# A change to a kernel

A Trainium2 kernel in raw Bass. Each change is traced through the code before it is run; then its result is given, and at the end why.

## The inputs

From the reference program:

~~~python
D_MODEL = 1024
BATCH = 1
SEQ = 256
DEPTH = 2
N_A_LAYERS = DEPTH // 2
N_B_LAYERS = DEPTH - N_A_LAYERS
CHUNK = 128
A_EXPAND = 2
A_WIDTH = A_EXPAND * D_MODEL
A_GROUPS = 16
A_GROUP_DIM = A_WIDTH // A_GROUPS
HEAD_DIM = 64
N_Q_HEADS = D_MODEL // HEAD_DIM
N_KV_HEADS = max(1, N_Q_HEADS // 8)
Q_PER_KV = N_Q_HEADS // N_KV_HEADS
B_WIDTH = N_Q_HEADS * HEAD_DIM
KV_WIDTH = N_KV_HEADS * HEAD_DIM
WINDOW = 128
ROPE_THETA = 10000.0
EPS = 1e-5
DEPTH_2 = 1
N_HEADS_NA = 8
N_HEADS_DIL = 8
D_NA = N_HEADS_NA * HEAD_DIM
D_DIL = N_HEADS_DIL * HEAD_DIM
D_MIX = D_NA + D_DIL
GRID_W = 64
NA_ROWS_MAX = 8
NA_COLS = 16
DIL_CONFIGS = ((128, 1), (512, 4), (2048, 16))
Q_BLOCK = 128
PEER_HEADS = 8
PEER_NKEYS = 128
PEER_N = PEER_NKEYS * PEER_NKEYS
PEER_DKEY = 256
PEER_TOPK = 16
PEER_TOKEN_BLOCK = 128
EPS_2 = 1e-6
_drawn_inputs = setup_inputs
def setup_inputs(seed=0):
    out = dict(first_inputs(seed))
    for name, value in second_inputs(seed + 1).items():
        if name != "x":
            out[name + "_2"] = value
    return out
def setup_inputs(seed=0):
    import zlib
    import numpy as np
    out = dict(_drawn_inputs(seed))
    spreads = {}
    factors = {'a_norm_g': 2.884,
     'a_ln_g': 7.664,
     'a_ln_b': 7.675,
     'a_bs': 3.901,
     'kv_norm_g': 5.844,
     'b_kv': 2.689,
     'b_norm_g': 5.599,
     'b_bq': 6.683,
     'b_sinks': 2.951,
     'norm1_g_2': 3.843,
     'na_rpb_2': 2.723,
     'out_norm_na_g_2': 60.495,
     'out_norm_dil_g_2': 57.524,
     'final_g_2': 22.632,
     'norm2_g_2': 15.012}
    for name, (base, spread) in spreads.items():
        noise = np.random.default_rng([zlib.crc32(name.encode()), seed]).standard_normal(out[name].shape)
        drawn = base * np.exp(spread * noise) if base else spread * noise
        out[name] = __import__('jax').numpy.asarray(drawn.astype(out[name].dtype))
    for name, factor in factors.items():
        out[name] = (out[name] * factor).astype(out[name].dtype)
    return out
~~~

## The kernel

This version passes the check below. Parts that the changes do not touch are left out, as marked.

~~~python
from contextlib import ExitStack
import numpy as np
import concourse.bass as bass
from concourse import mybir
F32 = mybir.dt.float32
F32R = mybir.dt.float32r
U32 = mybir.dt.uint32
ALU = mybir.AluOpType
ACT = mybir.ActivationFunctionType
AX_X = mybir.AxisListType.X
P = 128
T = 256
NT = T // P
D = 1024
KC = D // P
CW = KC * P
AW = 2048
AG = AW // P
HD = 64
NPAIR = 8
NMOD = 6 * D // P
NK = 128
PH = 8
TOPK = 16
# ... lines 25 to 27 left out
RING = 4
C_V, C_UG = 0, AG
C_AOUT = C_UG + 2 * AG
C_KV = C_AOUT + 2 * KC
C_QG = C_KV + 2
C_BOUT = C_QG + 2 * NPAIR
C_V2 = C_BOUT + KC
# ... lines 35 to 41 stand in the diff
LATE = NK - EARLY
NCHUNK = C_UV + 2 * LATE
assert C_WQ % RING == 2 and EARLY % RING == 0 and C_UV % RING == 2
V_AG, V_KG, V_BG, V_BQ, V_BK, V_N1, V_N2 = 0, 8, 16, 24, 32, 33, 41
V_ADAB, V_OG = 49, 49 + NMOD
V_FG = V_OG + 8
NVEC = V_FG + 8
ROWS = [TOPK // (a + 1) for a in range(TOPK)]
STARTS = [sum(ROWS[:a]) for a in range(TOPK)]
NCAND = sum(ROWS)
class Chain:
    def __init__(self, eng, sem):
        self.eng, self.sem, self.n = eng, sem, 0
    def mark(self, ins):
        self.n += 1
        ins.then_inc(self.sem, 1)
        return self.n
    def after(self, n):
        self.eng.wait_ge(self.sem, n)
    def __call__(self, ins):
        self.after(self.mark(ins))
def up(c, g=None, per=1):
    return c if g is None else g * per + c
def tiles(view, c, g=None, per=1, width=1):
    if g is None:
        return view[:, c:c + width]
    n = view.shape[1] // per * per
    grouped = view[:, 0:n].rearrange("p (g j) n -> p g j n", j=per)
    return grouped[:, bass.ds(g + c // per, 1), c % per:c % per + width].rearrange("p a j n -> p (a j) n")
def column(view, c, g=None, per=1):
    if g is None:
        return view[:, c:c + 1]
    n = view.shape[1] // per * per
    return view[:, 0:n].rearrange("p (g j) -> p g j", j=per)[:, bass.ds(g + c // per, 1), c % per]
def two_block_kernel(nc, stream, xT, vecs, cI, cB, rows, wsT, adaT, att_bias, skT, spill, out):
    with ExitStack() as ctx:
        def sb(name, shape, dt=F32):
            return ctx.enter_context(nc.sbuf_tensor(name, shape, dt))
        def sem(name):
            return ctx.enter_context(nc.semaphore(name))
        raw = sb("raw", [P, RING, CW])
        WH = sb("WH", [P, RING, CW], F32R)
        WL = sb("WL", [P, RING, CW], F32R)
        X1H = sb("X1H", [P, KC, T], F32R)
        X1L = sb("X1L", [P, KC, T], F32R)
        idio = sb("idio", [P, 2 * P])
        ident, iota = idio[:, 0:P], idio[:, P:2 * P]
        ones = sb("ones", [P, P])
        vec = sb("vec", [P, NVEC])
        small = sb("small", [P, 168])
        tmp = [sb(f"tmp{i}", [P, T]) for i in range(6)]
# ... lines 93 to 108 stand in the diff
            return nc.alloc_sbuf_tensor_at(name, shape, dt, offset=base + off)
        x = at("x", 0, [P, KC, T])
        uR = at("uR", 8, [P, 2, T])
        X2H = at("X2H", 8, [P, KC, T], F32R)
        X2L = at("X2L", 16, [P, KC, T], F32R)
# ... lines 114 to 143 left out
        on = at("on", 95, [P, NT, P])
        t3 = at("t3", 96, [P, 2, T])
        gr2 = at("gr2", 98, [P, 2, T])
        th = at("th", 100, [P, 2, T])
        F = at("F", 68, [P, KC, T])
# ... lines 149 to 155 stand in the diff
        i16 = at("i16", 74, [P, NT, 2 * PH, TOPK])
        cand = at("cand", 76, [P, NT * PH, NCAND])
        cid = at("cid", 79.5, [P, NT * PH, NCAND])
        best = at("best", 83, [P, NT * PH, TOPK])
        pos = at("pos", 84, [P, NT * PH, TOPK], U32)
        posf = at("posf", 85, [P, NT * PH, TOPK])
        sid = at("sid", 86, [P, NT * PH, TOPK])
        i1 = at("i1", 87, [P, NT * PH, TOPK])
        i2 = at("i2", 88, [P, NT * PH, TOPK])
        sk = at("sk", 99, [P, 2, NK])
        sc2 = at("sc2", 90, [P, NT, NK])
        ix8 = at("ix8", 91, [P, NT, TOPK], U32)
        g2b = at("g2b", 92, [P, D])
        diags = at("diags", 100, [P, KC, P])
        zsum = at("zsum", 91.5, [P, NT * PH])
        posi = at("posi", 104, [P, NT * PH, TOPK], U32)
# ... lines 172 to 187 left out
        ps = ctx.enter_context(nc.psum_tensor("ps", [P, 8, 512], F32))
        raw_in = [sem(f"raw_in{i}") for i in range(RING)]
        h_done, l_done, chunk_done = sem("h_done"), sem("l_done"), sem("chunk_done")
        x_in, c_in, a_in, b_in, sk_in = sem("x_in"), sem("c_in"), sem("a_in"), sem("b_in"), sem("sk_in")
        ada_in = [sem(f"ada_in{i}") for i in range(2)]
        bias_in = [sem(f"bias_in{i}") for i in range(2)]
        ada_used = sem("ada_used")
        dve_link, act_link = sem("dve_link"), sem("act_link")
        sum_ready, psn_ready, m_ready, root_ready, r_ready = (
            sem("sum_ready"), sem("psn_ready"), sem("m_ready"), sem("root_ready"), sem("r_ready"))
        rt_ready, rtok_ready = sem("rt_ready"), sem("rtok_ready")
        ones_ready, cb_ready = sem("ones_ready"), sem("cb_ready")
        sq_ready, sacc_done, x_ready = sem("sq_ready"), sem("sacc_done"), sem("x_ready")
        xg_ready, xh_ready, xl_ready = sem("xg_ready"), sem("xh_ready"), sem("xl_ready")
        yf_ready, yh_ready, yl_ready = sem("yf_ready"), sem("yh_ready"), sem("yl_ready")
        v_out, st_done = sem("v_out"), sem("st_done")
        ln_m, ln_root, xhat_ready = sem("ln_m"), sem("ln_root"), sem("xhat_ready")
        ws_ready, vs_ready, sv_mm = sem("ws_ready"), sem("vs_ready"), sem("sv_mm")
        ur_ready, th_ready = sem("ur_ready"), sem("th_ready")
        gr_ready, sg_ready, svb_ready = sem("gr_ready"), sem("sg_ready"), sem("svb_ready")
        k_ready, v_ready = sem("k_ready"), sem("v_ready")
        qb_ready, rope_mm, rope_s, rope_c, q_ready = (
            sem("qb_ready"), sem("rope_mm"), sem("rope_s"), sem("rope_c"), sem("q_ready"))
        s_mm, s_ready, mx_ready, negm_ready, dsk_ready = (
            sem("s_mm"), sem("s_ready"), sem("mx_ready"), sem("negm_ready"), sem("dsk_ready"))
        p_ready, es_ready, den_ready, rc_ready = sem("p_ready"), sem("es_ready"), sem("den_ready"), sem("rc_ready")
        pt_mm, pt_ready, o_mm, on_ready, ot_mm, ot_done = (
            sem("pt_mm"), sem("pt_ready"), sem("o_mm"), sem("on_ready"), sem("ot_mm"), sem("ot_done"))
        gate_ready = sem("gate_ready")
        qt_ready, sc_mm, sc_ready, sc_used = sem("qt_ready"), sem("sc_mm"), sem("sc_ready"), sem("sc_used")
        tr_mm, spill_done = sem("tr_mm"), sem("spill_done")
# ... lines 219 to 225 stand in the diff
            sem("gelu_ready"), sem("w_ready"), sem("wh_ready"), sem("wl_ready"))
        fin_in, fy_ready, fsum_ready, out_ready, out_done = (
            sem("fin_in"), sem("fy_ready"), sem("fsum_ready"), sem("out_ready"), sem("out_done"))
        ada_sum, ln_r, t_ready, mxs_ready, mt_ready = (
            sem("ada_sum"), sem("ln_r"), sem("t_ready"), sem("mxs_ready"), sem("mt_ready"))
        vg_ready, mg_ready, acc_clear, diag_ready = (
            sem("vg_ready"), sem("mg_ready"), sem("acc_clear"), sem("diag_ready"))
        block = ctx.enter_context(nc.Block())
        @block.sync
        def _(sp):
            def load(c, g=None, group=None, j=0):
                if g is not None or c >= RING:
                    sp.wait_ge(l_done, up(c - RING + 1, g, RING))
                slot = c % RING
                if g is None:
                    sp.dma_start(raw[:, slot, :], stream[c]).then_inc(raw_in[slot], 16)
                else:
                    sp.dma_start(raw[:, slot:slot + 1, :], group[j][:, bass.ds(g, 1), :]).then_inc(raw_in[slot], 16)
# ... lines 244 to 261 left out
            for k, loads in enumerate(later):
                for j in range(RING):
                    load(RING * (k + 1) + j)
                    if j == 1:
                        for dst, src, done in loads:
                            sp.dma_start(dst, src).then_inc(done, 16)
            first = len(later) + 1
            rounds = NCHUNK // RING
            cs = groups(RING * first, rounds - first)
            with sp.Fori(0, rounds - first) as g:
                for j in range(RING):
                    load(RING * first + j, g, cs, j)
            for c in range(RING * rounds, NCHUNK):
                load(c)
            sp.wait_ge(w_ready, LATE)
# ... lines 277 to 283 left out
            sp.wait_ge(out_done, 16 * NT)
        def fours(eng, n, step):
            for j in range(4):
                step(j)
# ... lines 288 to 305 stand in the diff
            ada_pairs = adaT.rearrange("(g j) p n -> j p g n", j=2)
            bias_pairs = att_bias.rearrange("(g j) p n -> j p g n", j=2)
            def load_ada(n, g=None):
                act.wait_ge(ada_used, up(n - 1, g, 2))
                src = adaT[n:n + 1].rearrange("a p n -> p a n") if g is None else ada_pairs[n % 2][:, bass.ds(g + n // 2, 1), :]
                act.dma_start(ada[:, n % 2:n % 2 + 1, :], src).then_inc(ada_in[n % 2], 16)
            def load_bias(m, g=None):
                act.wait_ge(s_ready, up(8 + m - 1, g, 2))
                src = att_bias[m:m + 1].rearrange("a p n -> p a n") if g is None else bias_pairs[m % 2][:, bass.ds(g + m // 2, 1), :]
                act.dma_start(bias[:, m % 2:m % 2 + 1, :], src).then_inc(bias_in[m % 2], 16)
            def hi(c, g=None):
                slot = c % RING
                act.wait_ge(raw_in[slot], up((c // RING + 1) * 16, g, 16))
                if g is not None or c >= RING:
                    act.wait_ge(chunk_done, up(c - RING + 1, g, RING))
                act.activation(WH[:, slot, :], raw[:, slot, :], ACT.Copy).then_inc(h_done, 1)
# ... lines 322 to 326 left out
            for kc in range(KC):
                act.wait_ge(xg_ready, kc + 1)
                act.activation(X1H[:, kc, :], xg0[:, kc, :], ACT.Copy).then_inc(xh_ready, 1)
# ... lines 330 to 334 left out
            def v_step(q, g=None):
                if g is not None or q >= 1:
                    hi(2 * q + 3, g)
                act.wait_ge(chunk_done, up(2 * q + 2, g, 4))
# ... lines 339 to 355 left out
            act.activation(small[:, 166:167], vec[:, 0:1], ACT.Silu).then_inc(act_link, 1)
            def y_high(n, g=None):
                act.wait_ge(yf_ready, up(n + 1, g, 2))
                act.activation(tiles(YH, n, g, 2), tmp[4 + n % 2][:, :].unsqueeze(1), ACT.Copy).then_inc(yh_ready, 1)
# ... lines 360 to 373 left out
            def sq_gained(n, g=None):
                act.wait_ge(x_ready, up(8 + n + 1, g, 4))
                act.wait_ge(sacc_done, up(8 + 2 * n - 1, g, 8))
                act.activation(tmp[4][:, :].unsqueeze(1), tiles(x, n, g, 4), ACT.Square).then_inc(sq_ready, 1)
                act.wait_ge(sacc_done, up(8 + 2 * n, g, 8))
                act.activation(tmp[3][:, :].unsqueeze(1), tiles(x, n, g, 4), ACT.Square,
                               scale=column(vec[:, V_FG:V_FG + 8], n, g, 4)).then_inc(sq_ready, 1)
            def sq_tile(k, src, ready, value, n, g, per):
# ... lines 382 to 384 left out
                act.activation(tmp[4][:, :].unsqueeze(1), tiles(src, n, g, per), ACT.Square).then_inc(sq_ready, 1)
            def aout_after(n, g=None):
                for i, XH in enumerate((X1H, X2H)):
                    act.wait_ge(xg_ready, up(KC + 2 * n + i + 1, g, 4))
                    act.activation(tiles(XH, n, g, 2), tmp[2 * i + n % 2][:, :].unsqueeze(1),
                                   ACT.Copy).then_inc(xh_ready, 1)
# ... lines 391 to 418 left out
            def pt_out(p, g):
# ... lines 420 to 422 left out
                for h in range(2):
                    act.activation(pT[:, h, :, :].rearrange("p k t -> p (k t)"), ps[:, 6 + h, :],
                                   ACT.Copy).then_inc(pt_ready, 1)
            def swa_step(m, g=None):
# ... lines 427 to 429 left out
                if g is not None or m >= 3:
                    act.wait_ge(yf_ready, up(AG + m - 2, g, 2))
                    act.activation(tiles(YH, m - 3, g, 2), tmp[4 + (m + 1) % 2][:, :].unsqueeze(1),
                                   ACT.Copy).then_inc(yh_ready, 1)
# ... lines 434 to 464 left out
            def x1_high(n0):
                for kc in range(KC):
                    act.wait_ge(xg_ready, n0 + kc + 1)
                    act.activation(X1H[:, kc, :], F[:, kc, :], ACT.Copy).then_inc(xh_ready, 1)
# ... lines 469 to 473 left out
            def v2_step(q, g):
                hi(C_V2 + 2 * q + 3, g)
                act.wait_ge(chunk_done, up(C_V2 + 2 * q + 2, g, 4))
                for t in range(NT):
                    act.activation(tiles(vC[:, t, :].rearrange("p (q n) -> p q n", n=T), q, g, 2),
                                   ps[:, q % 2 * 2 + t:q % 2 * 2 + t + 1, 0:T], ACT.Copy).then_inc(v_out, 1)
# ... lines 480 to 483 left out
            def mix_step(m, g=None):
                if m < 8:
                    hi(C_QK + 2 * m + 3, g)
                    act.wait_ge(chunk_done, up(C_QK + 2 * m + 1, g, 4))
                    act.wait_ge(s_mm, up(8 + m - 1, g, 2))
                    act.activation(qs[:, m % 2, :], ps[:, m % 2, 0:T], ACT.Copy).then_inc(qt_ready, 1)
# ... lines 490 to 501 left out
            def norm_high(k):
                for n in range(4 * k, 4 * k + 4):
                    act.wait_ge(yf_ready, AG + 8 + n + 1)
                    act.activation(YH[:, n, :], FY[:, n, :], ACT.Copy).then_inc(yh_ready, 1)
# ... lines 506 to 511 left out
            def cout_step(n, g=None):
                hi(C_COUT + 3 + n, g)
# ... lines 514 to 517 left out
            with act.Fori(1, 2) as g:
# ... lines 519 to 524 left out
            act.wait_ge(act_link, 1)
            link.n = 1
            for i in range(4):
                link(act.activation(xtok[:, i // 2, i % 2 * 512:i % 2 * 512 + 512], ps[:, 4 + i, :], ACT.Copy))
            act.dma_start(spill[:, 0:NT * D], xtok[:, :, :].rearrange("p t n -> p (t n)")).then_inc(spill_done, 16)
            act.wait_ge(tr_mm, 2)
# ... lines 531 to 547 stand in the diff
                for n in range(4):
                    wq_step(n, g)
# ... lines 550 to 585 stand in the diff
                act.wait_ge(chunk_done, C_UV + 1 if g is None and i == 0 else up(C_UV + 2 * i, g, 4))
                if g is not None or i >= 2:
                    act.wait_ge(wl_ready, up(EARLY + i - 1, g, 2))
                act.activation(tmp[i % 2][:, :], ps[:, i % 2, 0:T], ACT.Gelu).then_inc(gelu_ready, 1)
            def w_high(i, g=None):
                act.wait_ge(w_ready, up(i + 1, g, 2))
                act.wait_ge(chunk_done, up(C_UV + 2 * i - 1, g, 4))
                act.activation(wvH[:, i % 2, :], tmp[2 + i % 2][:, :], ACT.Copy).then_inc(wh_ready, 1)
            hi(C_UV + 3)
            gelu(0)
            w_high(0)
            hi(C_UV + 4)
            hi(C_UV + 5)
            def column_step(i, g=None):
                gelu(i, g)
                w_high(i, g)
                hi(C_UV + 4 + 2 * i, g)
# ... lines 603 to 618 left out
        def _(dve):
            link = Chain(dve, dve_link)
            def lo(c, g=None):
                slot = c % RING
                dve.wait_ge(h_done, up(c + 1, g, RING))
                if g is not None or c >= RING:
                    dve.wait_ge(chunk_done, up(c - RING + 1, g, RING))
                dve.tensor_tensor(WL[:, slot, :], raw[:, slot, :], WH[:, slot, :].bitcast(F32),
                                  ALU.subtract).then_inc(l_done, 1)
            def ada_tile(n, g=None):
# ... lines 629 to 634 left out
                dve.tensor_copy(column(modT, n, g, 2), st2).then_inc(ada_used, 1)
# ... lines 636 to 658 left out
            for kc in range(KC):
                dve.wait_ge(xh_ready, kc + 1)
                dve.tensor_tensor(X1L[:, kc, :], xg0[:, kc, :], X1H[:, kc, :].bitcast(F32),
                                  ALU.subtract).then_inc(xl_ready, 1)
# ... lines 663 to 666 left out
            def v_step(q, g=None):
# ... lines 668 to 673 left out
                for t in range(NT):
                    dve.wait_ge(v_out, up(2 * q + t + 1, g, 4))
                    dve.bn_stats(tiles(vst[:, t, :, :], q, g, 2),
                                 tiles(V[:, t, :].rearrange("p (q n) -> p q n", n=T), q, g, 2)).then_inc(st_done, 1)
# ... lines 678 to 690 left out
            for t in range(NT):
                dve.tensor_scalar(V[:, t, :], V[:, t, :], mv[:, 2 * t:2 * t + 1], rstd[:, t:t + 1],
                                  ALU.subtract, ALU.mult).then_inc(xhat_ready, 1)
            def y_low(n, count, src, g, per):
                dve.wait_ge(yh_ready, up(count + 1, g, per))
                dve.tensor_tensor(tiles(YL, n, g, per), src, tiles(YH, n, g, per).bitcast(F32),
                                  ALU.subtract).then_inc(yl_ready, 1)
            def ug_step(n, g=None):
                lo(C_UG + 3 + 2 * n, g)
                dve.wait_ge(chunk_done, up(C_UG + 1 + 2 * n, g, 4))
# ... lines 701 to 704 left out
                dve.wait_ge(chunk_done, up(C_UG + 2 + 2 * n, g, 4))
                dve.tensor_tensor(tmp[n % 2][:, :], ps[:, 2 + n % 2, 0:T], R[:, 0, :], ALU.mult).then_inc(gr_ready, 1)
                dve.wait_ge(sv_mm, up(n + 1, g, 2))
                dve.tensor_tensor(tmp[2 + n % 2][:, :].rearrange("p (c t) -> p c t", c=NT),
                                  ps[:, 4 + n % 2, 0:T].rearrange("p (c t) -> p c t", c=NT),
                                  tiles(bsb, n, g, 2).broadcast_to([P, NT, P]), ALU.add).then_inc(svb_ready, 1)
# ... lines 711 to 719 left out
            def x_low(XL, XH, n, count, src, g, per, cper):
                dve.wait_ge(xh_ready, up(count + 1, g, cper))
                dve.tensor_tensor(tiles(XL, n, g, per), src, tiles(XH, n, g, per).bitcast(F32),
                                  ALU.subtract).then_inc(xl_ready, 1)
# ... lines 724 to 726 left out
            def aout_step(n, g=None):
                lo(C_AOUT + 3 + 2 * n, g)
                lo(C_AOUT + 4 + 2 * n, g)
                dve.wait_ge(chunk_done, up(C_AOUT + 2 + 2 * n, g, 4))
# ... lines 731 to 734 left out
                for i, gain in enumerate((V_KG, V_BG)):
                    dve.tensor_scalar(tmp[2 * i + n % 2][:, :].unsqueeze(1), tiles(x, n, g, 2),
                                      column(vec[:, gain:gain + 8], n, g, 2), None, ALU.mult).then_inc(xg_ready, 1)
# ... lines 738 to 763 left out
            dve.wait_ge(chunk_done, C_KV + 1)
# ... lines 765 to 769 left out
            dve.wait_ge(chunk_done, C_KV + 2)
# ... lines 771 to 774 left out
            def soft_in(p, g, sinks):
# ... lines 776 to 785 left out
                ins = dve.scalar_tensor_tensor(out=s[:, :, :].rearrange("p (h t) k -> p h (t k)", h=2),
                                               in0=ps[:, 4:6, :], scalar=HD ** -0.5, in1=b,
                                               op0=ALU.mult, op1=ALU.add)
                ins.then_inc(s_ready, 1)
# ... lines 790 to 792 left out
                if sinks:
                    sink = tiles(sinkb, p, g, 2)
                    dve.tensor_tensor(mx.unsqueeze(1), mx.unsqueeze(1), sink, ALU.max).then_inc(mxs_ready, 1)
# ... lines 796 to 798 left out
                if sinks:
                    dve.tensor_tensor(dsk.unsqueeze(1), negm.unsqueeze(1), sink, ALU.add).then_inc(dsk_ready, 1)
# ... lines 801 to 818 left out
            def swa_step(m, g=None):
# ... lines 820 to 828 left out
                if m < 8:
                    dve.wait_ge(chunk_done, up(C_QG + 1 + 2 * m, g, 4))
# ... lines 831 to 843 left out
                if m < 8:
                    dve.wait_ge(chunk_done, up(C_QG + 2 + 2 * m, g, 4))
# ... lines 846 to 861 left out
            def bout_step(n, g):
                lo(C_BOUT + 3 + n, g)
                dve.wait_ge(chunk_done, up(C_BOUT + n + 1, g, 4))
# ... lines 865 to 877 left out
            def modulated(k, gains, shifts):
# ... lines 879 to 886 left out
                for kc in range(KC):
                    dve.wait_ge(xh_ready, (3 + k) * KC + kc + 1)
                    dve.tensor_tensor(X1L[:, kc, :], F[:, kc, :], X1H[:, kc, :].bitcast(F32),
                                      ALU.subtract).then_inc(xl_ready, 1)
# ... lines 891 to 897 left out
            def mix_step(m, g=None):
                if m < 8:
                    lo(C_QK + 2 * m + 3, g)
                if g is not None or m >= 3:
                    dve.wait_ge(ot_mm, up(8 + m - 2, g, 2))
                    dve.tensor_copy(tiles(oT, m - 3, g, 2), ps[:, 2 + m % 2:3 + m % 2, T:2 * T]).then_inc(ot_done, 1)
# ... lines 904 to 907 left out
                if m < 8:
                    lo(C_QK + 2 * m + 4, g)
                    dve.wait_ge(chunk_done, up(C_QK + 2 * m + 2, g, 4))
# ... lines 911 to 936 left out
            def cout_step(n, g):
                lo(C_COUT + 3 + n, g)
                dve.wait_ge(chunk_done, up(C_COUT + n + 1, g, 4))
# ... lines 940 to 946 left out
            dve.tensor_tensor(diags[:, :, :], ident.unsqueeze(1).broadcast_to([P, KC, P]),
                              mod[:, 40:48].unsqueeze(2).broadcast_to([P, KC, P]), ALU.mult).then_inc(diag_ready, 1)
            rms(6, D, EPS_B, ps[:, 7, 0:T])
            modulated(1, s2, mod[:, 24:32])
            def top16(rows, firsts, bests, places):
# ... lines 952 to 958 left out
                    link.after(replaced)
                    d.append(link.mark(dve.max(b[:, 8:16], rest)))
                for rest, b, place, second in zip(firsts, bests, places, d):
                    link.after(second)
# ... lines 963 to 969 stand in the diff
                link.after(last)
                dve.tensor_copy(i16[:, :, n, :], ix8[:, :, :]).then_inc(sc_used, 1)
            dve.wait_ge(sc_used, 2 * PH)
            vr = v16[:, :, :, :].rearrange("p t (h q) k -> p (t h) q k", q=2)
            ir = i16[:, :, :, :].rearrange("p t (h q) k -> p (t h) q k", q=2)
            steps_ = [(a, a + 1, ROWS[a], STARTS[a]) for a in range(8)] + [(8, TOPK, 1, STARTS[8])]
            R16 = NT * PH
            for a, b, n, at0 in steps_:
# ... lines 978 to 985 left out
                link.mark(dve.scalar_tensor_tensor(out=cid[:, :, at0:at0 + w], in0=ia, scalar=float(NK), in1=ib,
# ... lines 987 to 994 left out
            dve.tensor_tensor(best[:, :, :], best[:, :, :], zsum[:, :].unsqueeze(2).broadcast_to([P, R16, TOPK]),
                              ALU.subtract).then_inc(exp_in, 1)
            link(dve.tensor_copy(posf[:, :, :], pos[:, :, :]))
            link(dve.tensor_tensor(eq[:, :, :, :].rearrange("p r k c -> p (r k) c"),
                                   posf[:, :, :].rearrange("p r k -> p (r k)").unsqueeze(2)
                                   .broadcast_to([P, R16 * TOPK, NCAND]),
                                   iota[:, 0:NCAND].unsqueeze(1).broadcast_to([P, R16 * TOPK, NCAND]), ALU.is_equal))
            link(dve.tensor_tensor(eq[:, :, :, :], eq[:, :, :, :],
                                   cid[:, :, :].unsqueeze(2).broadcast_to([P, R16, TOPK, NCAND]), ALU.mult))
            link(dve.tensor_reduce(sid[:, :, :], eq[:, :, :, :], AX_X, ALU.add))
            link(dve.tensor_copy(pos[:, :, :], sid[:, :, :]))
            link(dve.tensor_scalar(posi[:, :, :], pos[:, :, :], 7, None, ALU.logical_shift_right))
            link(dve.tensor_scalar(pos[:, :, :], pos[:, :, :], NK - 1, None, ALU.bitwise_and))
            link(dve.tensor_copy(i1[:, :, :], posi[:, :, :]))
            link(dve.tensor_copy(i2[:, :, :], pos[:, :, :]))
            dve.wait_ge(exp_ready, 1)
            link(dve.tensor_reduce(zsum[:, :], best[:, :, :], AX_X, ALU.add))
            link(dve.reciprocal(zsum[:, :], zsum[:, :]))
# ... lines 1013 to 1048 stand in the diff
            def gated(i, g=None):
# ... lines 1050 to 1059 stand in the diff
                dve.tensor_tensor(wvL[:, i % 2, :], tmp[2 + i % 2][:, :], wvH[:, i % 2, :].bitcast(F32),
                                  ALU.subtract).then_inc(wl_ready, 1)
            lo(C_UV + 3)
            gated(0)
            w_low(0)
            lo(C_UV + 4)
            lo(C_UV + 5)
            def column_step(i, g=None):
                gated(i, g)
                w_low(i, g)
                lo(C_UV + 4 + 2 * i, g)
                lo(C_UV + 5 + 2 * i, g)
            column_step(1)
            column_step(2)
            with dve.Fori(1, (LATE - 4) // 2) as g:
# ... lines 1075 to 1081 left out
            dve.wait_ge(chunk_done, NCHUNK)
# ... lines 1083 to 1097 left out
        def _(pool):
# ... lines 1099 to 1103 left out
            def v_affine(n, g=None):
                if g is not None or n >= 2:
                    pool.wait_ge(sv_mm, up(n - 1, g, 2))
                src = Vg[:, n] if g is None else \
# ... lines 1108 to 1168 left out
            with pool.Fori(0, KC) as g:
# ... lines 1170 to 1175 left out
            with pool.Fori(0, 4) as g:
                add_square(24, tmp[5][:, :], g)
            clear(qb[:, 0, :], 5)
            with pool.Fori(0, 4) as g:
                add_square(28, qb[:, 0, :], g)
            pool.wait_ge(psn_ready, 6)
# ... lines 1182 to 1201 stand in the diff
            pe.wait_ge(c_in, 32)
            def product(out_ap, stat, mov, k0=0, first=True, last=True):
                sH, sL, mH, mL = (*stat, *mov)
                for kc in range(KC):
                    for i, (a, b) in enumerate(((sH, mH), (sH, mL), (sL, mH))):
# ... lines 1207 to 1209 left out
            def weight(W, slot, n=1):
                if n == 1:
                    return lambda kc: W[:, slot, kc * P:(kc + 1) * P]
                return lambda kc: W[:, slot:slot + n, kc * P:(kc + 1) * P]
            def acts(X, k0=0):
                return lambda kc: X[:, k0 + kc, :]
            def feature_tile(c, g, bank, XH, XL, k0=0, first=True, last=True):
                pe.wait_ge(l_done, up(c + 1, g, RING))
                mm = product(ps[:, bank, 0:T], (weight(WH, c % RING), weight(WL, c % RING)),
                             (acts(XH, k0), acts(XL, k0)), first=first, last=last)
                mm.then_inc(chunk_done, 1)
            def token_tiles(c, g, bank, XH, XL, n):
                pe.wait_ge(l_done, up(c + n, g, RING))
# ... lines 1223 to 1230 left out
                mm.then_inc(chunk_done, n)
# ... lines 1232 to 1378 left out
            def mix_step(m, g=None):
                if m < 8:
                    pe.wait_ge(v_out, 24) if g is None and m < 2 else pe.wait_ge(qt_ready, up(m - 1, g, 2))
                    feature_tile(C_QK + 2 * m, g, m % 2, X1H, X1L)
                if 1 <= m <= 8:
                    p = m - 1
                    pe.wait_ge(qt_ready, up(p + 1, g, 2))
# ... lines 1386 to 1417 left out
            pe.wait_ge(diag_ready, 1)
            for i in range(2):
                mm = pe.matmul(ps[:, 2 + i, :], ones[:, :],
                               diags[:, 4 * i:4 * i + 4, :].rearrange("p k n -> p (k n)"), start=True, stop=True)
# ... lines 1422 to 1439 stand in the diff
                for n in range(4):
                    wq_step(n, g)
# ... lines 1442 to 1466 stand in the diff
                slot = c % RING
                for t in range(NT):
                    ts_ = slice(t * P, (t + 1) * P)
                    for h in range(2):
                        hs = slice(h * 512, (h + 1) * 512)
                        for i, (a, b) in enumerate(((wvH, WH), (wvH, WL), (wvL, WH))):
                            mm = pe.matmul(ps[:, 4 + 2 * t + h, :], a[:, j % 2, ts_], b[:, slot, hs],
                                           start=(first and i == 0), stop=(last and i == 2),
                                           skip_group_check=True)
                mm.then_inc(chunk_done, 1)
            def up_tile(i, c, g=None):
# ... lines 1478 to 1486 stand in the diff
            with pe.Fori(0, (LATE - 2) // 2) as g:
                for i in (1, 2):
                    up_tile(i + 1, C_UV + 1 + 2 * i, g)
                    down(EARLY + i, C_UV + 2 + 2 * i, g)
            down(NK - 1, NCHUNK - 1, last=True)
def _constants():
    ident = np.eye(P, dtype=np.float32)
    iota = np.tile(np.arange(P, dtype=np.float32), (P, 1))
    half = HD // 2
    perm = np.zeros((P, P), np.float32)
    for f in range(P):
        if f % HD < half:
            perm[f + half, f] = -1.0
        else:
            perm[f - half, f] = 1.0
# ... lines 1502 to 1510 left out
    for span, step in ((128, 1), (512, 4), (2048, 16)):
# ... lines 1512 to 1581 left out
~~~

## The check

Each version is built for the chip and then run in the instruction-level simulator with its race detector on. The run must end, and the outputs must be finite and agree with the reference within bounds. A version can fail by a data race, a semaphore race, a deadlock, NaN or inf, wrong values, a read of memory that it has not written, or a refusal by the build. The simulator fills memory that was never written with NaN and refuses most reads of bytes that still belong to an earlier tile.

## Change 1, to the kernel above

~~~diff
--- before.py
+++ after.py
@@ -35,7 +35,8 @@
 C_QK = C_V2 + KC
 C_COUT = C_QK + 2 * NPAIR
 C_WQ = C_COUT + KC
-EARLY = 20
+TOP = 20
+EARLY = TOP + T // 8
 C_U = C_WQ + 2 * PH
 C_V1 = C_U + EARLY
 C_UV = C_V1 + EARLY
@@ -93,16 +94,15 @@
         base_wv = nc.sbuf_base
         wvH = sb("wvH", [P, 2, T], F32R)
         wvL = sb("wvL", [P, 2, T], F32R)
+        hot_more = sb("hot_more", [P, 6 * NK])
         base = nc.sbuf_base
-        W = sb("W", [P, EARLY, T])
-        G = sb("G", [P, T, LATE])
-        assert nc.lookup_mloc(W).addr == base and nc.lookup_mloc(wvH).addr == base_wv
+        A = sb("A", [P, NK, T])
+        assert nc.lookup_mloc(A).addr == base and nc.lookup_mloc(wvH).addr == base_wv
         base_hot = nc.lookup_mloc(tmp[3]).addr
-        free_slot = (C_V1 + 3) % RING * CW * 4
-        O1 = nc.alloc_sbuf_tensor_at("O1", [P, 8, NK], F32, offset=nc.lookup_mloc(WH).addr + free_slot)
-        O2 = [nc.alloc_sbuf_tensor_at("O2a", [P, 2, 4, NK], F32, offset=base_hot),
-              nc.alloc_sbuf_tensor_at("O2b", [P, 2, 4, NK], F32, offset=nc.lookup_mloc(WL).addr + free_slot)]
-        assert base_hot + 8 * NK * 4 <= base
+        O1 = nc.alloc_sbuf_tensor_at("O1", [P, 8, NK], F32, offset=base_hot)
+        O2a = nc.alloc_sbuf_tensor_at("O2a", [P, 4, NK], F32, offset=base_hot + 8 * NK * 4)
+        O2b = nc.alloc_sbuf_tensor_at("O2b", [P, 2, 4, NK], F32, offset=base_hot + 12 * NK * 4)
+        assert base_hot + 20 * NK * 4 <= base
         def at(name, kib, shape, dt=F32):
             off = int(kib * 1024)
             assert off + int(np.prod(shape[1:])) * 4 <= T * NK * 4, name
@@ -149,7 +149,7 @@
         FY = at("FY", 76, [P, KC, T])
         bias = at("bias", 100, [P, 2, 4 * T])
         vC = at("vC", 108, [P, NT, D])
-        eq = at("eq", EARLY, [P, NT * PH, TOPK, NCAND])
+        eq = at("eq", TOP, [P, NT * PH, TOPK, NCAND])
         qt = at("qt", 68, [P, 2, T])
         sc = at("sc", 70, [P, 2, NT, NK])
         v16 = at("v16", 72, [P, NT, 2 * PH, TOPK])
@@ -219,7 +219,7 @@
         lists_ready, lt_mm, lt_ready, exp_in, exp_ready = (
             sem("lists_ready"), sem("lt_mm"), sem("lt_ready"), sem("exp_in"), sem("exp_ready"))
         hot2_ready = [sem(f"hot2_ready{i}") for i in range(2)]
-        gm_ready = sem("gm_ready")
+        gm_ready, prod_ready = sem("gm_ready"), sem("prod_ready")
         dist_ready, dist2_ready = sem("dist_ready"), sem("dist2_ready")
         hot_ready, gate_mm, gate_out = sem("hot_ready"), sem("gate_mm"), sem("gate_out")
         gelu_ready, w_ready, wh_ready, wl_ready = (
@@ -288,18 +288,14 @@
             with eng.Fori(1, n // 4) as g:
                 for j in range(4):
                     step(j, g)
-        def hot2_in(e, half, g=None):
-            i2s = tmp[2][:, :].rearrange("p (g j) -> p g j", j=4)
-            k = 2 * e + half
-            i2s = i2s[:, k] if g is None else \
-                i2s.rearrange("p (g k) j -> p k g j", k=4)[:, k, bass.ds(g, 1), :].rearrange("p a j -> p (a j)")
+        def hot2_in(e, half):
+            i2s = tmp[2][:, 8 * e + 4 * half:8 * e + 4 * half + 4]
             return iota.unsqueeze(1).broadcast_to([P, 4, NK]), i2s.unsqueeze(2).broadcast_to([P, 4, NK])
-        def rounds(eng, step):
-            step(0)
-            step(1)
-            with eng.Fori(1, T // 16) as g:
-                step(0, g)
-                step(1, g)
+        def in_place(e):
+            return TOP + max(0, e - 1)
+        def gate_bank(e):
+            return 4 + 2 * (e % 2)
+        ROUNDS = T // 8
         @block.scalar
         def _(act):
             link = Chain(act, act_link)
@@ -531,17 +527,22 @@
             for i in range(2):
                 link(act.activation(g2b[:, i * 512:i * 512 + 512], ps[:, 2 + i, :], ACT.Copy))
             act.dma_start(spill[:, NT * D:NT * D + D], g2b[:, :]).then_inc(spill_done, 16)
-            def wq_step(n, g=None):
-                hi(C_WQ + 3 + n, g)
+            def qt_out(n, g=None):
                 act.wait_ge(chunk_done, up(C_WQ + 1 + n, g, 4))
                 if g is not None or n >= 2:
                     act.wait_ge(sc_mm, up(n - 1, g, 4))
                 act.activation(qt[:, n % 2, :], ps[:, n % 2, 0:T], ACT.Copy).then_inc(qt_ready, 1)
+            def sc_out(n, g=None):
                 act.wait_ge(sc_mm, up(n + 1, g, 4))
                 if g is not None or n >= 2:
                     act.wait_ge(sc_used, up(n - 1, g, 4))
                 act.activation(sc[:, n % 2, :, :].rearrange("p t n -> p (t n)"), ps[:, 2 + n % 2, 0:T],
                                ACT.Copy).then_inc(sc_ready, 1)
+            def wq_step(n, g=None):
+                hi(C_WQ + 3 + n, g)
+                qt_out(n, g)
+                if g is not None or n >= 1:
+                    sc_out(n - 1, g)
             for n in range(4):
                 wq_step(n)
             with act.Fori(1, 4) as g:
@@ -550,36 +551,51 @@
             def early_step(j, g=None):
                 hi(C_U + 3 + j, g)
                 act.wait_ge(chunk_done, up(C_U + j + 1, g, 4))
-                act.activation(tiles(W, j, g, 4), ps[:, j % 2:j % 2 + 1, 0:T], ACT.Gelu).then_inc(gelu_ready, 1)
-            fours(act, EARLY, early_step)
+                act.activation(tiles(A, j, g, 4), ps[:, j % 2:j % 2 + 1, 0:T], ACT.Gelu).then_inc(gelu_ready, 1)
+                if g is None and j == 0:
+                    sc_out(2 * PH - 1)
+            fours(act, TOP, early_step)
             act.wait_ge(exp_in, 1)
             act.activation(best[:, :, :], best[:, :, :], ACT.Exp).then_inc(exp_ready, 1)
             act.wait_ge(lt_mm, 1)
             for i in range(3):
                 act.activation(tmp[i][:, :], ps[:, 4 + i, 0:T], ACT.Copy).then_inc(lt_ready, 1)
             act.wait_ge(spill_done, 32)
-            def eight_step(e, g=None):
-                o = O2[1][:, e, :, :].rearrange("p k n -> p (k n)")
-                act.wait_ge(dist_ready, up(e + 1, g, 2))
+            def hot_second(e):
+                o = O2b[:, e % 2, :, :].rearrange("p k n -> p (k n)")
+                act.wait_ge(dist_ready, e + 1)
                 act.activation(o, o, ACT.Square).then_inc(dist2_ready, 1)
-                act.wait_ge(dist2_ready, up(e + 1, g, 2))
+                act.wait_ge(dist2_ready, e + 1)
                 act.activation(o, o, ACT.Relu, bias=ones[:, 0:1], scale=-1.0).then_inc(hot2_ready[1], 1)
-                if g is not None or e >= 1:
-                    gates_out(e - 1, g)
-            def gates_out(e, g=None):
-                for n in range(2):
-                    act.wait_ge(gate_mm, up(8 * e + 4 * n + 4, g, 16))
-                    late = tiles(G[:, :, :].rearrange("p (q t) n -> p q (t n)", t=4), 2 * e + n, g, 4)
-                    act.activation(late.rearrange("p a (t n) -> p (a t) n", t=4),
-                                   ps[:, 2 * (e % 2) + n, :].rearrange("p (t n) -> p t n", t=4)[:, :, EARLY:NK],
-                                   ACT.Copy).then_inc(gate_out, 1)
-            rounds(act, eight_step)
-            gates_out(T // 8 - 1)
-            act.wait_ge(gm_ready, T // 8)
+            def gates_out(e):
+                act.wait_ge(gate_mm, 8 * e + 8)
+                src = ps[:, gate_bank(e):gate_bank(e) + 2, :].rearrange("p b (t n) -> p (b t) n", t=4)
+                act.activation(A[:, in_place(e):NK, 8 * e:8 * e + 8].rearrange("p j t -> p t j"),
+                               src[:, :, in_place(e):NK], ACT.Copy).then_inc(gate_out, 1)
+            def gelu_round(m):
+                j, n = TOP + m, min(T, 8 * (m + 2))
+                act.wait_ge(chunk_done, C_U + j + 1)
+                if m >= 2:
+                    act.wait_ge(prod_ready, m - 1)
+                ins = act.activation(ps[:, j % 2, T:T + n], ps[:, j % 2, 0:n], ACT.Gelu)
+                if n < T:
+                    ins = act.activation(A[:, j, n:T], ps[:, j % 2, n:T], ACT.Gelu)
+                ins.then_inc(gelu_ready, 1)
+            hot_second(0)
+            for e in range(ROUNDS):
+                if e >= 1:
+                    gelu_round(e - 1)
+                hi(C_U + TOP + 3 + e)
+                if e + 1 < ROUNDS:
+                    hot_second(e + 1)
+                gates_out(e)
+            gelu_round(ROUNDS - 1)
+            act.wait_ge(gm_ready, ROUNDS)
+            act.wait_ge(prod_ready, ROUNDS)
             def early_down(j, g=None):
                 if g is not None or j >= 2:
                     act.wait_ge(chunk_done, up(C_V1 + j - 1, g, 4))
-                act.activation(wvH[:, j % 2:j % 2 + 1, :], tiles(W, j, g, 4), ACT.Copy).then_inc(wh_ready, 1)
+                act.activation(wvH[:, j % 2:j % 2 + 1, :], tiles(A, j, g, 4), ACT.Copy).then_inc(wh_ready, 1)
                 hi(C_V1 + 3 + j, g)
             fours(act, EARLY, early_down)
             def gelu(i, g=None):
@@ -963,7 +979,6 @@
                     last = link.mark(dve.max_index(place[:, 8:16], b[:, 8:16], rest))
                 return last
             for n in range(2 * PH):
-                lo(C_WQ + 3 + n)
                 dve.wait_ge(sc_ready, n + 1)
                 last = top16([sc[:, n % 2, t, :] for t in range(NT)], [sc2[:, t, :] for t in range(NT)],
                              [v16[:, t, n, :] for t in range(NT)], [ix8[:, t, :] for t in range(NT)])
@@ -1013,36 +1028,42 @@
             dve.tensor_tensor(best[:, :, :], best[:, :, :], zsum[:, :].unsqueeze(2).broadcast_to([P, R16, TOPK]),
                               ALU.mult).then_inc(lists_ready, 1)
             dve.wait_ge(lt_ready, 3)
-            dve.wait_ge(gelu_ready, EARLY)
-            by_eights = W[:, :, :].rearrange("p j (e t) -> p e t j", t=8)
-            def early_gated(e, g=None):
-                dve.wait_ge(gate_out, up(2 * e + 2, g, 4))
-                if g is None:
-                    w8 = by_eights[:, e]
-                else:
-                    w8 = by_eights.rearrange("p (g k) t j -> p k g t j", k=2)[:, e % 2, bass.ds(g + e // 2, 1)]\
-                        .rearrange("p a t j -> p (a t) j")
-                gates = ps[:, 2 * (e % 2):2 * (e % 2) + 2, :].rearrange("p b (t n) -> p (b t) n", t=4)[:, :, 0:EARLY]
-                dve.tensor_tensor(w8, w8, gates, ALU.mult).then_inc(gm_ready, 1)
-            def eight_step(e, g=None):
-                if g is not None or e >= 2:
-                    early_gated(e - 2, g)
-                    dve.wait_ge(gate_mm, up(8 * e - 12, g, 16))
-                dve.tensor_tensor(O2[0][:, e, :, :], *hot2_in(e, 0, g), ALU.is_equal).then_inc(hot2_ready[0], 1)
+            def gated_round(e):
+                dve.wait_ge(gate_mm, 8 * e + 8)
+                dve.wait_ge(gelu_ready, in_place(e))
+                gates = ps[:, gate_bank(e):gate_bank(e) + 2, :].rearrange("p b (t n) -> p (b t) n", t=4)
+                done = A[:, 0:in_place(e), 8 * e:8 * e + 8].rearrange("p j t -> p t j")
+                dve.tensor_tensor(done, done, gates[:, :, 0:in_place(e)], ALU.mult).then_inc(gm_ready, 1)
+            def product_round(m):
+                j, n = TOP + m, min(T, 8 * (m + 2))
+                dve.wait_ge(gelu_ready, j + 1)
+                dve.wait_ge(gate_out, min(ROUNDS, m + 2))
+                dve.tensor_tensor(A[:, j, 0:n], A[:, j, 0:n], ps[:, j % 2, T:T + n], ALU.mult).then_inc(prod_ready, 1)
+            for e in range(ROUNDS):
+                if e >= 1:
+                    dve.wait_ge(gate_mm, 8 * e - 4)
+                dve.tensor_tensor(O2a[:, :, :], *hot2_in(e, 0), ALU.is_equal).then_inc(hot2_ready[0], 1)
                 for n in range(8):
-                    if g is not None or e >= 1:
-                        dve.wait_ge(gate_mm, up(8 * e + n - 7, g, 16))
-                    dve.tensor_scalar(O1[:, n, :], iota, column(tmp[1], 8 * e + n, g, 16),
-                                      column(tmp[0], 8 * e + n, g, 16), ALU.is_equal, ALU.mult).then_inc(hot_ready, 1)
-            rounds(dve, eight_step)
-            early_gated(T // 8 - 2)
-            early_gated(T // 8 - 1)
-            dve.wait_ge(gm_ready, T // 8)
+                    if e >= 1:
+                        dve.wait_ge(gate_mm, 8 * e + n - 7)
+                    t = 8 * e + n
+                    dve.tensor_scalar(O1[:, n, :], iota, tmp[1][:, t:t + 1], tmp[0][:, t:t + 1],
+                                      ALU.is_equal, ALU.mult).then_inc(hot_ready, 1)
+                if e >= 1:
+                    gated_round(e - 1)
+                if e >= 2:
+                    product_round(e - 2)
+            gated_round(ROUNDS - 1)
+            product_round(ROUNDS - 2)
+            product_round(ROUNDS - 1)
+            dve.wait_ge(gm_ready, ROUNDS)
+            dve.wait_ge(prod_ready, ROUNDS)
+            dve.wait_ge(l_done, C_V1 + 3)
             def early_down(j, g=None):
                 dve.wait_ge(wh_ready, up(j + 1, g, 4))
                 if g is not None or j >= 2:
                     dve.wait_ge(chunk_done, up(C_V1 + j - 1, g, 4))
-                dve.tensor_tensor(wvL[:, j % 2:j % 2 + 1, :], tiles(W, j, g, 4),
+                dve.tensor_tensor(wvL[:, j % 2:j % 2 + 1, :], tiles(A, j, g, 4),
                                   wvH[:, j % 2:j % 2 + 1, :].bitcast(F32), ALU.subtract).then_inc(wl_ready, 1)
                 lo(C_V1 + 3 + j, g)
             fours(dve, EARLY, early_down)
@@ -1050,10 +1071,8 @@
                 dve.wait_ge(gelu_ready, up(EARLY + i + 1, g, 2))
                 if g is not None or i >= 2:
                     dve.wait_ge(wl_ready, up(EARLY + i - 1, g, 2))
-                gi = G[:, :, i:i + 1] if g is None else \
-                    G[:, :, 1:LATE - 1].rearrange("p t (g j) -> p j t g", j=2)[:, i - 1, :, bass.ds(g, 1)]
-                dve.tensor_tensor(tmp[2 + i % 2][:, :].unsqueeze(2), tmp[i % 2][:, :].unsqueeze(2), gi,
-                                  ALU.mult).then_inc(w_ready, 1)
+                dve.tensor_tensor(tmp[2 + i % 2][:, :].unsqueeze(1), tmp[i % 2][:, :].unsqueeze(1),
+                                  tiles(A, EARLY + i, g, 2), ALU.mult).then_inc(w_ready, 1)
             def w_low(i, g=None):
                 dve.wait_ge(wh_ready, up(EARLY + i + 1, g, 2))
                 dve.wait_ge(chunk_done, up(C_UV + 2 * i - 1, g, 4))
@@ -1182,20 +1201,24 @@
             clear(tmp[5][:, :], 6)
             with pool.Fori(0, KC) as g:
                 add_square(32, tmp[5][:, :], g)
-            pool.wait_ge(l_done, C_U + 3)
-            def early_low(j, g=None):
-                c = C_U + 3 + j
+            pool.wait_ge(l_done, C_WQ + 3)
+            def pool_low(c, g=None):
                 slot = c % RING
                 pool.wait_ge(h_done, up(c + 1, g, RING))
                 pool.tensor_tensor(WL[:, slot, :], raw[:, slot, :], WH[:, slot, :].bitcast(F32),
                                    ALU.subtract).then_inc(l_done, 1)
-            fours(pool, EARLY, early_low)
+            fours(pool, 2 * PH + TOP, lambda n, g=None: pool_low(C_WQ + 3 + n, g))
             pool.wait_ge(lt_ready, 3)
-            def eight_step(e, g=None):
-                if g is not None:
-                    pool.wait_ge(gate_mm, up(8 * e - 8, g, 16))
-                pool.tensor_tensor(O2[1][:, e, :, :], *hot2_in(e, 1, g), ALU.subtract).then_inc(dist_ready, 1)
-            rounds(pool, eight_step)
+            def distance(e):
+                if e >= 2:
+                    pool.wait_ge(gate_mm, 8 * e - 8)
+                pool.tensor_tensor(O2b[:, e % 2, :, :], *hot2_in(e, 1), ALU.subtract).then_inc(dist_ready, 1)
+            distance(0)
+            distance(1)
+            for e in range(ROUNDS):
+                pool_low(C_U + TOP + 3 + e)
+                if e + 2 < ROUNDS:
+                    distance(e + 2)
         @block.tensor
         def _(pe):
             pe.wait_ge(ones_ready, 1)
@@ -1422,18 +1445,21 @@
             mm.then_inc(tr_mm, 1)
             pe.wait_ge(xl_ready, 5 * KC)
             pe.wait_ge(sk_in, 16)
-            def wq_step(n, g=None):
-                pe.wait_ge(qt_ready, up(8 + n - 1, g, 4))
-                feature_tile(C_WQ + n, g, n % 2, X1H, X1L)
+            def key_scores(n, g=None):
                 pe.wait_ge(qt_ready, up(8 + n + 1, g, 4))
-                if g is None and n == 0:
-                    pe.wait_ge(act_link, 7)
                 if g is not None or n >= 2:
                     pe.wait_ge(sc_ready, up(n - 1, g, 4))
                 for t in range(NT):
                     mm = pe.matmul(ps[:, 2 + n % 2, t * P:(t + 1) * P], qt[:, n % 2, t * P:(t + 1) * P],
                                    sk[:, n % 2, :], start=True, stop=True)
                 mm.then_inc(sc_mm, 1)
+            def wq_step(n, g=None):
+                pe.wait_ge(qt_ready, up(8 + n - 1, g, 4))
+                feature_tile(C_WQ + n, g, n % 2, X1H, X1L)
+                if g is None and n == 0:
+                    pe.wait_ge(act_link, 7)
+                if g is not None or n >= 1:
+                    key_scores(n - 1, g)
             for n in range(4):
                 wq_step(n)
             with pe.Fori(1, 4) as g:
@@ -1442,25 +1468,33 @@
             def early_up(j, g=None):
                 if g is not None or j >= 2:
                     pe.wait_ge(gelu_ready, up(j - 1, g, 4))
+                else:
+                    pe.wait_ge(qt_ready, 8 + 2 * PH - 1 + j)
                 feature_tile(C_U + j, g, j % 2, X1H, X1L)
-            fours(pe, EARLY, early_up)
+                if g is None and j == 0:
+                    key_scores(2 * PH - 1)
+            fours(pe, TOP, early_up)
             pe.wait_ge(lists_ready, 1)
             for i, src in enumerate((best, i1, i2)):
                 for t in range(NT):
                     mm = pe.transpose(ps[:, 4 + i, t * P:(t + 1) * P],
                                       src[:, t * PH:(t + 1) * PH, :].rearrange("p h k -> p (h k)"), ident)
             mm.then_inc(lt_mm, 1)
-            def eight_step(e, g=None):
+            pe.wait_ge(lt_ready, 3)
+            for e in range(ROUNDS):
+                if e >= 2:
+                    pe.wait_ge(gm_ready, e - 1)
+                    pe.wait_ge(gate_out, e - 1)
                 for n in range(8):
                     half, k = n // 4, n % 4
                     if k == 0:
-                        if g is not None:
-                            pe.wait_ge(gm_ready, up(e - 1, g, 2))
-                        pe.wait_ge(hot2_ready[half], up(e + 1, g, 2))
-                    pe.wait_ge(hot_ready, up(8 * e + n + 1, g, 16))
-                    pe.matmul(ps[:, 2 * e + half, k * P:(k + 1) * P], O1[:, n, :], O2[half][:, e, k, :],
+                        pe.wait_ge(hot2_ready[half], e + 1)
+                    pe.wait_ge(hot_ready, 8 * e + n + 1)
+                    moving = O2a[:, k, :] if half == 0 else O2b[:, e % 2, k, :]
+                    pe.matmul(ps[:, gate_bank(e) + half, k * P:(k + 1) * P], O1[:, n, :], moving,
                               start=True, stop=True).then_inc(gate_mm, 1)
-            rounds(pe, eight_step)
+                pe.wait_ge(gelu_ready, TOP + e - 1)
+                feature_tile(C_U + TOP + e, None, (TOP + e) % 2, X1H, X1L)
             def down(j, c, g=None, per=2, first=False, last=False):
                 pe.wait_ge(l_done, up(c + 1, g, RING))
                 pe.wait_ge(wl_ready, up(j + 1, g, per))
@@ -1478,9 +1512,10 @@
                 if g is not None or i >= 2:
                     pe.wait_ge(gelu_ready, up(EARLY + i - 1, g, 2))
                 feature_tile(c, g, i % 2, X1H, X1L)
-            pe.wait_ge(lt_ready, 3)
+            pe.wait_ge(gm_ready, ROUNDS)
+            pe.wait_ge(gate_out, ROUNDS)
             fours(pe, EARLY, lambda j, g=None: down(j, C_V1 + j, g, per=4, first=(g is None and j == 0)))
-            pe.wait_ge(gm_ready, T // 8)
+            pe.wait_ge(gelu_ready, EARLY)
             up_tile(0, C_UV)
             up_tile(1, C_UV + 1)
             down(EARLY, C_UV + 2)
~~~

### Trace

1. The hunks, in order.
- Constants: `TOP = 20`, `EARLY = TOP + T // 8` = 52, so LATE = 76.
- Buffers: `hot_more` is added, `A` [P,128,256] replaces W and G, and O1/O2a/O2b sit at `base_hot`.
- `eq` sits at TOP; `prod_ready` is new; `rounds` gives way to `in_place`, `gate_bank`, `ROUNDS` = 32.
- ACT: `wq_step` is split into `qt_out` and a delayed `sc_out`; `hot_second` and `gelu_round` are new, and `gates_out` is rewritten.
- DVE: `lo(C_WQ+3+n)` and the `gate_out` wait of `early_gated` go; `gated_round` and `product_round` come.
- Pool: `pool_low` from C_WQ+3, and `distance`.
- PE: delayed `key_scores`, gate banks 4..7, one U tile per round in bank 0 or 1.

2. Space. raw, WH, WL: 49152. X1H, X1L: 16384. idio 1024, ones 512, vec 113*4 = 452, small 672, tmp 6144, wvH and wvL 4096, hot_more 3072, A 131072. The sum is 212580 against about 212,800, so about 200 bytes remain and small padding fits. The hot region is tmp3..5 (3072) + 4096 + 3072 = 10240 = 20*128*4, exactly the asserted size.

3. Constants. EARLY % 4 = 0, and C_UV = C_U + 104 keeps residue 2. NCHUNK is C_U + 104 + 152, the same total as before. The visible DVE column loop runs g = 1..35 and reaches i = 72, leaving 73..75 to unprinted lines, as 105..107 remained before. The stream packing is also left out.

4. Does the delayed key scoring still pair slots? PE `wq_step(0, g)` calls `key_scores(-1, g)`: slot (-1)%2 = 1 for tile 4g-1, which is odd, waiting `qt_ready` 8+4g. ACT `qt_out(n)` waits `sc_mm` n-1, so scores n-2 have finished with that qt slot. The last tile is 15: PE runs `key_scores(2 * PH - 1)` after U tile 0, and ACT runs `sc_out(15)` after gelu 0. U tiles 0 and 1 wait `qt_ready` 23 and 24, covering ACT's last reads of banks 0 and 1. The `act_link` 7 wait precedes `key_scores(0)`. This closes.

5. Who supplies the WL chunks? DVE's `cout_step` ends at C_COUT+10 = C_WQ+2. Pool waits `l_done` C_WQ+3 and does 36 chunks, to C_U+22. Its rounds do C_U+23 to C_U+54 = C_V1+2. DVE then waits `l_done` C_V1+3 and resumes at C_V1+3. One engine at a time increments, and each `h_done` implies `chunk_done` c-3, so WL slot reuse is ordered.

6. Can the rounds deadlock? At e = 2, PE wants `gm_ready` 1 and `gate_out` 1, both products of round 0. It wants `gelu_ready` 21, from `gelu_round(0)` in ACT trip 1, which needs U tile 0 only. In a middle trip e, ACT's `gelu_round(e-1)` needs U tile e-1 and `prod_ready` e-2. Product e-3 runs in DVE trip e-1 and needs `gate_out` e-1, from ACT trip e-2. Every edge points back. At e = 31 `distance` stops, and the tail waits are for 32 items that are all issued. No cycle.

7. Are the gates complete? For j = TOP+m, gates with e <= m+1 are stored in A, covering tokens 0..8(m+2)-1. `product_round` covers exactly `n = min(T, 8 * (m + 2))` and waits `gate_out` m+2. Later tokens come from gelu in `A[:, j, n:T]`; `gated_round(e)` waits `gelu_ready` TOP+e-1, so j <= TOP+e-2 is written. At m = 31, n = 256 and only the PSUM half is used. Values agree.

8. Hot buffer reuse. O2a waits `gate_mm` 8e-4, O1[n] waits 8e+n-7, and O2b waits 8e-8 at its parity. Each covers its previous reader. The early-down writes to wvH and wvL follow `gm_ready` 32, which follows the last gate matmul. The gate writes over best, i1, i2 follow `lt_mm`, and `spill_done` 32 covers xtok and g2b.

9. Operand legality. `gelu_round` writes fp32 into PSUM from ScalarE. `product_round` has one PSUM input, and so does `gated_round`. Both gate views are [P,8,n]. `tiles(A, EARLY+i, g, 2)` gives row 2g+53 for i = 1, and its shape matches the unsqueezed tmp.

10. Which engines share gate banks? `gates_out(e)` waits only `gate_mm` 8e+8 and reads `gate_bank(e)` and the next bank. `gated_round(e)` waits `gate_mm` 8e+8 and `gelu_ready` TOP+e-1, then reads the same two banks. At e = 0 these are banks 4 and 5. Before, DVE waited `gate_out` 2e+2, so ACT's read came first; that wait is gone. Does the gelu wait replace it? `gelu_ready` TOP+e-1 comes from `gelu_round(e-2)` in ACT trip e-1, before `gates_out(e)`. It does not. The Trainium skill's PSUM page says ScalarE-read against VectorE-read in one bank and quadrant collides on hardware, disjoint columns included.

11. Is the U bank protected from PE while DVE uses its upper half? `product_round(m)` reads `ps[:, j % 2, T:T + n]`. U tile m+2 writes the same bank, columns 0..255. Before it PE waits `gm_ready` m+1, `gate_out` m+1 and `gelu_ready` TOP+m+1. For m = 0, e = 2: PE needs `gated_round(0)`, issued in DVE trip 1, and `gelu_round(0)`. `product_round(0)` is last in DVE trip 2, after the O1 builds that release PE's gate matmuls and after `gated_round(1)`. Of DVE trip 2, PE needs only the O2a and O1 builds before starting U tile 2 in bank 0. No printed wait of PE in the loop names `prod_ready`, and ACT's wait `prod_ready` m-1 in `gelu_round(m)` covers only products two back. PE write and DVE read of bank 0 are unordered, and likely to overlap since a tile is 24 matmuls. Bytes are disjoint, so only a bank-level rule sees it.

12. Other bank pairs. ACT's `gelu_round(m)` precedes U tile m+2 by `gelu_ready`, and follows product m-2. PE's gate banks wait on both readers. The down banks 4..7 wait `gm_ready` and `gate_out` 32.

13. Weighing. Arithmetic, counts, space and liveness hold. Two bank orders are missing: PE U tile m+2 against DVE product m, and ACT against DVE on the gate banks, which is met first, at e = 0. The remaining doubt is whether the check treats disjoint columns or two reads in one bank as a conflict. The forecast is a PSUM bank conflict.

Verdict before the run: it fails with a data race (chance of passing: 42 in 100).

### Result

The version failed with a data race.

~~~text
PsumBankConflict: PSUM bank conflict (core 0): DVE READ(ps) and the earlier Activation READ(ps) both use PSUM bank 4, partitions 0-31, and nothing orders them: the earlier instruction is Activation instruction #572 and engine DVE is only synchronized with Activation instructions through #568.
Prior Instruction I-1580 : ACT Activation wait:S[gate_mm]>=8 out=[dt.float32@A_set+5120:[[32768, 128], [1, 8], [256, 108]]] in=[dt.float32@ps_set+2068:[[4096, 128], [128, 8], [1, 108]], 0, 1, 0] func=ActivationFunctionType.Copy  update:S[gate_out]++1
Current Instruction I-4426 : DVE TensorTensor wait:S[gelu_ready]>=20 out=[dt.float32@A_set:[[32768, 128], [1, 8], [256, 20]]] in=[dt.float32@A_set:[[32768, 128], [1, 8], [256, 20]], dt.float32@ps_set+2048:[[4096, 128], [128, 8], [1, 20]]] op=AluOpType.mult  update:S[gm_ready]++1
~~~

## Trying a fix

Step 10 found it: Activation instruction #572 is `gates_out(0)`, DVE's TensorTensor is `gated_round(0)`, both reading bank 4, with DVE synchronized only through #568. DVE needs `gate_out` e+1. Step 11's unordered product and U tile need PE to wait `prod_ready` e-1.

~~~diff
--- before.py
+++ after.py
@@ -1031,4 +1031,5 @@
             def gated_round(e):
                 dve.wait_ge(gate_mm, 8 * e + 8)
+                dve.wait_ge(gate_out, e + 1)
                 dve.wait_ge(gelu_ready, in_place(e))
                 gates = ps[:, gate_bank(e):gate_bank(e) + 2, :].rearrange("p b (t n) -> p (b t) n", t=4)
@@ -1495,4 +1496,6 @@
                               start=True, stop=True).then_inc(gate_mm, 1)
                 pe.wait_ge(gelu_ready, TOP + e - 1)
+                if e >= 2:
+                    pe.wait_ge(prod_ready, e - 1)
                 feature_tile(C_U + TOP + e, None, (TOP + e) % 2, X1H, X1L)
             def down(j, c, g=None, per=2, first=False, last=False):
~~~

`gate_out` e+1 puts ACT's read of both gate banks before DVE's, and `prod_ready` e-1 puts product e-2 before U tile e in the same bank. The new risk is deadlock. Product e-2 needs gate matmuls issued before that tile and `gate_out` e from ACT trip e-1, which needs only U tile e-2, so every edge points back. Space and counts do not change; a fault hidden in unprinted lines remains possible. Chance of passing: 84 in 100.

The patched version passed the check.

The run confirms that both waits together pass the check, though not on a chip. The `gate_out` wait cures the fault; `prod_ready`, never tried alone, closes step 11's pair, which no message named. Given up are ScalarE's copy overlapping VectorE's product on one round's gates, and U tile e overlapping product e-2. The forecast's "needs only U tile e-2" is false: ACT trip e-1 also needs `gate_mm` 8e and, from e = 4, `prod_ready` e-3.

## Why change 1 failed

The deciding rule is the Trainium skill's PSUM page: two engines may not use one bank and quadrant unordered, and reads against reads count. The page reports error 1004 and wrong data when such reads overlap on trn2, so a chip would be harmed when they coincide. Before the change, `dve.wait_ge(gate_out, up(2 * e + 2, g, 4))` in `early_gated` kept the order.

The trace in hindsight. Step 10 decided it. Its "`gelu_ready` TOP+e-1", also in step 7, is false at e = 0: `in_place(0)` is TOP, so the wait is 20, not 19. Step 10's source for it, `gelu_round(e-2)`, holds only from e = 2; at e = 0 and e = 1 the wait is met by the last early gelu. The conclusion stands. Step 6's "At e = 31 `distance` stops" is off: the guard `e + 2 < ROUNDS` makes trip 29 the last to issue one, for round 31; its finding of no cycle is unaffected.

The result settles step 13's doubt: disjoint columns and two reads do count. Step 11's pair, PE's U tile m+2 against `product_round(m)` in bank j%2, is unordered by the failing version's printed waits. The patched version orders it, since PE waits `prod_ready` e-1 before U tile e; that product needs gate matmuls only through trip e-1, that is, `gate_mm` 8e.

Step 3 left the stream packing and tail columns to unprinted lines.

To carry over. When a change removes a wait that ordered two engines on one PSUM bank and quadrant, check that another wait still orders them, for reads and writes alike and even for disjoint columns; a wait of both readers on the matmul that feeds them does not order the readers. Do the same for a result parked in the unused half of a bank that TensorE will write again.
